# A change to a kernel

A Trainium2 kernel in raw Bass. Each change is traced through the code before it is run; then its result is given, and at the end why.

## The inputs

From the reference program:

~~~python
D_MODEL = 1024
BATCH = 1
SEQ = 256
DEPTH = 2
N_META = 16
BLOCK = 128
META_PAD = BLOCK - N_META
RMS_EPS = 1e-6
NEG_INF = -1e30
LRU_WIDTH = D_MODEL // 2
LRU_HEADS = 8
LRU_BLOCK_W = LRU_WIDTH // LRU_HEADS
CONV_W = 4
LRU_C = 8.0
ATT_HEADS = 8
ATT_KV_HEADS = 2
ATT_HEAD_DIM = 64
WINDOW = 128
ROPE_THETA = 500000.0
ROT_DIM = ATT_HEAD_DIM // 4
Q_WIDTH = ATT_HEADS * ATT_HEAD_DIM
KV_WIDTH = ATT_KV_HEADS * ATT_HEAD_DIM
AB_IN_WIDTH = 2 * LRU_WIDTH + Q_WIDTH + 2 * KV_WIDTH
AB_OUT_WIDTH = LRU_WIDTH + Q_WIDTH
SPLIT_AB = (LRU_WIDTH, 2 * LRU_WIDTH, 2 * LRU_WIDTH + Q_WIDTH, 2 * LRU_WIDTH + Q_WIDTH + KV_WIDTH)
RET_HEADS = 4
RET_QK_DIM = D_MODEL // RET_HEADS
RET_V_DIM = 2 * D_MODEL // RET_HEADS
RET_THETA = 10000.0
RET_IN_WIDTH = 6 * D_MODEL
SPLIT_RET = (D_MODEL, 2 * D_MODEL, 4 * D_MODEL)
D_FF = -(-8 * D_MODEL // (3 * 256)) * 256
F32 = jnp.float32
HEAD_DIM = 64
ROT_DIM_2 = HEAD_DIM // 4
DIFF_HEADS = 4
DIFF_VDIM = 2 * HEAD_DIM
SB_HEADS = 8
def setup_inputs(seed=0):
    out = dict(first_inputs(seed))
    for name, value in second_inputs(seed + 1).items():
        if name != "x":
            out[name + "_2"] = value
    return out
def setup_inputs(seed=0):
    import zlib
    import numpy as np
    out = dict(_drawn_inputs(seed))
    spreads = {}
    factors = {'mix_norm_ab': 2.922,
     'lru_b_a': 27.203,
     'lru_b_i': 8.0,
     'q_norm': 8.0,
     'k_norm': 8.0,
     'attn_sinks': 200.0,
     'lam_q1_2': 2.756,
     'diff_norm_g_2': 65.484,
     'g_ffn1_pre_2': 17.481,
     'g_ffn1_post_2': 109.022,
     'g_mix_post_2': 60.013,
     'g_ffn2_pre_2': 18.774,
     'g_ffn2_post_2': 139.637,
     'mix_norm_ret': 26.409,
     'ffn_norm': 5.404,
     'w_moba_o_2': 3.43,
     'g_mix_pre_2': 3.689}
    for name, (base, spread) in spreads.items():
        noise = np.random.default_rng([zlib.crc32(name.encode()), seed]).standard_normal(out[name].shape)
        drawn = base * np.exp(spread * noise) if base else spread * noise
        out[name] = __import__('jax').numpy.asarray(drawn.astype(out[name].dtype))
    for name, factor in factors.items():
        out[name] = (out[name] * factor).astype(out[name].dtype)
    return out
~~~

## The kernel

This version passes the check below. Parts that the changes do not touch are left out, as marked.

~~~python
import math
from contextlib import ExitStack
import numpy as np
import concourse.bass as bass
from concourse import mybir
F32 = mybir.dt.float32
F32R = mybir.dt.float32r
ALU = mybir.AluOpType
ACT = mybir.ActivationFunctionType
AX = mybir.AxisListType
P = 128
D = 1024
KT = D // P
META = 16
SEQ = 256
T1 = SEQ + META
T2 = SEQ
FF = 2816
NFF = FF // P
# ... lines 20 to 22 left out
SLOTS = 4
AHEAD = 2
CH = 2048
# ... lines 26 to 29 left out
TOK = [(0, META), (META, META + P), (META + P, T1)]
C_ID, C_TRI, C_ONE, C_PERM, C_NEGC, C_NEGT = (i * P for i in range(6))
# ... lines 32 to 35 left out
C_W = C_RC + 64
# ... lines 37 to 40 left out
G_MIX0, G_FFN, G_RET, G_CW, G_CB, G_BA, G_BI, G_LAM, G_QN, G_KN = 0, 8, 24, 32, 48, 52, 56, 60, 64, 65
NA = 66
G2 = NA
G_DG = G2 + 96
NB = 98
def tables():
# ... lines 47 to 49 left out
    row, col = a[:, None], a[None, :]
# ... lines 51 to 60 left out
    half = ROT // 2
# ... lines 62 to 107 left out
def build_program(nc, a):
    es = ExitStack()
    with es:
# ... lines 111 to 119 left out
        w_lo = place("w_lo", [P, SLOTS, CH], F32R, raw_at)
        w_hi, _ = new("w_hi", [P, SLOTS, CH], F32R)
        hT, _ = new("hT", [P, KT, T1])
        xn_hi, xn_at = new("xn_hi", [P, KT * T1], F32R)
        xn_lo, _ = new("xn_lo", [P, KT * T1], F32R)
        act_hi, a_at = new("act_hi", [P, NFF * T1], F32R)
        act_lo, _ = new("act_lo", [P, NFF * T1], F32R)
        _, y_at = new("Y", [P, 48 * T1])
        cst, _ = new("cst", [P, C_W])
        gcol, _ = new("gcol", [P, NA + NB])
        sacc, _ = new("sacc", [P, T1])
        std, _ = new("std", [P, T1])
        rstd, _ = new("rstd", [P, T1])
        hsq, _ = new("hsq", [P, 2, T1])
        misc, _ = new("misc", [P, 16])
        tokc, _ = new("tokc", [P, 16])
        rs1, _ = new("rs1", [P, 2, T1])
        mask_r, _ = new("mask_r", [P, 4, P], F32R)
# ... lines 138 to 150 left out
        x_nat, va, vb = layer_map(y_at, [("x_nat", [P, 3, D]), ("va", [P, P]), ("vb", [P, P])], y_end)
        out_sb, = layer_map(y_at, [("out_sb", [P, 2, D])], y_end)
        y0, e0, pt0, pts0, lru_w, c0, xsq, lamv, lamc = layer_map(y_at, [("y0", [P, 10, T1]), ("e0", [P, 8, 432]), ("pt0", [P, 4, 384]),
                                                           ("pts0", [P, T1]), ("lru_w", [P, 8, P]), ("c0", [P, M_W]), ("xsq", [P, D]), ("lamv", [P, 4, 2 * 64]), ("lamc", [P, 8])], y_end)
        xp, xc, la, li, lt, n0sq, vn0, rt0, rsw, kf, sm0, lam0, hr0, f0, hx0, dg, x3, sk8 = layer_map(
# ... lines 156 to 159 left out
        ssx, sdx, rx, r2x = (x3[:, n, :] for n in range(4))
        la2 = xp[:, :, 0:T1]
# ... lines 162 to 171 left out
        mo_hi, mo_lo = ([place(f"mo_{part}{x}", [P, 4 * T2], F32R, (qn_at, vn2_at, e2_at)[x] + q * 16 * T2) for x in range(3)]
                        for q, part in enumerate(("hi", "lo")))
        rsT = [rstd[:, 0:T1], rstd[:, 0:T2]]
# ... lines 175 to 177 left out
        ps = es.enter_context(nc.psum_tensor("banks", [P, 8 * 512], F32))
        def bank(b, n=1):
            return ps[:, b * 512:(b + n) * 512].rearrange("p (b c) -> p b c", c=512)
        ident, tri, ones = cst[:, C_ID:C_ID + P], cst[:, C_TRI:C_TRI + P], cst[:, C_ONE:C_ONE + P]
        perm, negc, negt = cst[:, C_PERM:C_PERM + P], cst[:, C_NEGC:C_NEGC + P], cst[:, C_NEGT:C_NEGT + P]
        ident_r, negc_r, negt_r, band_r = (mask_r[:, n, :] for n in range(4))
        sgn = cst[:, C_SGN:C_SGN + 384]
        eps_c, zero_c, one_c, qg8 = misc[:, 0:1], misc[:, 1:2], misc[:, 2:3], misc[:, 3:4]
        nlam = [misc[:, 4 + l:5 + l] for l in range(2)]
        sinks = misc[:, 8:16]
# ... lines 188 to 197 stand in the diff
            sem(name)
        raw_in = [S[f"raw{j}"] for j in range(4)]
        def chain(e, name):
            count = counts.setdefault(name, [0])
            def link(ins):
                count[0] += 1
                ins.then_inc(S[name], 1)
                e.wait_ge(S[name], count[0])
            return link
# ... lines 207 to 217 left out
        def load(e, n0, i, src, shape):
            if n0 >= SLOTS:
                e.wait_ge(S["pe_chunk"], n0 - SLOTS + 1 + 4 * i)
            kt, c = shape
            dst = raw[:, n0 % SLOTS, 0:kt * c].rearrange("p (k c) -> p k c", c=c)
            e.dma_start(dst, src).then_inc(raw_in[n0 % SLOTS], 16)
        def split_hi(n0, i):
            if n0 >= CHUNKS:
                return
            nc.scalar.wait_ge(raw_in[n0 % SLOTS], 16 * (n0 // SLOTS + 1) + 16 * i)
            if isinstance(i, int) and n0 in BOTH:
                nc.scalar.wait_ge(S[f"raw_up{BOTH.index(n0) % 2}"], 16 * (BOTH.index(n0) // 2 + 1))
            nc.scalar.activation(w_hi[:, n0 % SLOTS, :], raw[:, n0 % SLOTS, :], ACT.Copy).then_inc(S["w_hi"], 1)
        def split_lo(n0, i):
            if n0 >= CHUNKS:
                return
            nc.vector.wait_ge(S["w_hi"], n0 + 1 + 4 * i)
            nc.vector.tensor_tensor(w_lo[:, n0 % SLOTS, :], raw[:, n0 % SLOTS, :], w_hi[:, n0 % SLOTS, :].bitcast(F32),
                                    ALU.subtract).then_inc(S["w_lo"], 1)
# ... lines 237 to 242 left out
        def pe_narrow(e, n0, i, k0, t, first=None, halves=(0, 1)):
            e.wait_ge(S["w_lo"], n0 + 1 + 4 * i)
# ... lines 245 to 252 left out
            if 1 in halves:
                last.then_inc(S["pe_chunk"], 1)
        def pe_wide(e, n0, k, chunks, xh, xl, t, xt0=0, i=0, ready=None, free=None, order=range(8)):
            e.wait_ge(S["w_lo"], n0 + 1 + 4 * i)
            for m in order:
# ... lines 258 to 270 left out
                if k == chunks - 1 and m != 7:
                    last.then_inc(S["pe_tile"], 1)
            last.then_inc(S["pe_chunk"], 1)
        def wait_tile(e, w, m):
            name = WIDE[w]
            if m < 7:
                e.wait_ge(S["pe_tile"], 7 * w + m + 1)
            else:
                e.wait_ge(S["pe_chunk"], BASE[name] + dict(PLAN)[name])
        pe, act, dve, pool, sp = nc.tensor, nc.scalar, nc.vector, nc.gpsimd, nc.sync
# ... lines 281 to 288 left out
        def pool_sumsq(s, pi, t):
            for kt in range(KT):
                pool.wait_ge(S["hsq"], 8 * (pi - 1) + kt + 1)
                if kt == 0:
                    if s:
                        pool.wait_ge(S["stat"], s)
                    pool.tensor_copy(sacc[:, 0:t], hsq[:, 0, 0:t]).then_inc(S["hacc"], 1)
                else:
                    pool.wait_ge(S["hacc"], 8 * (pi - 1) + kt)
                    pool.tensor_tensor(sacc[:, 0:t], sacc[:, 0:t], hsq[:, kt % 2, 0:t], ALU.add).then_inc(S["hacc"], 1)
        def pe_stat(name, value, t):
            pe.wait_ge(S[name], value)
            pe.matmul(ps[:, 7 * 512:7 * 512 + t], ones, sacc[:, 0:t], start=True, stop=True).then_inc(S["stat"], 1)
        def act_std(s, t):
            act.wait_ge(S["stat"], s + 1)
            act.activation(std[:, 0:t], ps[:, 7 * 512:7 * 512 + t], ACT.Sqrt, bias=eps_c, scale=1.0 / D).then_inc(S["std"], 1)
        def dve_rstd(s, t):
            dve.wait_ge(S["std"], s + 1)
            dve.reciprocal(rstd[:, 0:t], std[:, 0:t]).then_inc(S["rstd"], 1)
            dve.wait_ge(S["rstd"], s + 1)
        def act_fill(pi, g0, base, off, t):
            for kt in range(KT):
                act.wait_ge(S["h_ready"], 8 * pi + kt + 1)
                if kt == 6:
                    act.wait_ge(S["pe_chunk"], base)
                act.activation(xn_hi[:, kt * t:(kt + 1) * t], hv(kt, off, t), ACT.Copy,
                               scale=gcol[:, g0 + kt:g0 + kt + 1]).then_inc(S["xh"], 1)
                if pi > 1 or kt >= 2:
                    act.wait_ge(S["hacc"], 8 * (pi - 1) + kt - 1)
                act.activation(hsq[:, kt % 2, 0:t], hv(kt, off, t), ACT.Square).then_inc(S["hsq"], 1)
        def dve_fill(f, kt, g0, off, t):
            dve.wait_ge(S["xh"], 8 * f + kt + 1)
            c = slice(kt * t, (kt + 1) * t)
            dve.scalar_tensor_tensor(out=xn_lo[:, c], in0=hv(kt, off, t), scalar=gcol[:, g0 + kt:g0 + kt + 1],
                                     in1=xn_hi[:, c].bitcast(F32), op0=ALU.mult, op1=ALU.subtract).then_inc(S["xl"], 1)
        def dve_residual(w, fill=None):
            for m in range(KT):
                wait_tile(dve, w, m)
                dve.tensor_tensor(hT[:, m, :], hT[:, m, :], ps[:, m * 512:m * 512 + T1], ALU.add).then_inc(S["h_ready"], 1)
# ... lines 328 to 344 left out
        def fill_wait(f, kt, tb):
            if f == 2:
                pe.wait_ge(S["xl"], 8 * 4 + kt + 1)
            else:
                pe.wait_ge(S["x2l"], 16 * (3 * ((f - 2) // 2) + 2 * (f % 2) - 1) + 8 * tb + kt + 1)
# ... lines 350 to 356 left out
        def pe_turn(j, tb, b):
            for half, done in enumerate(("yva", "yvd")):
# ... lines 359 to 363 left out
                ins.then_inc(S["yT"], 1)
        def pe_xffn(f, j):
            fi, base, dn = f - 2, BASE[f"gu{f}"], BASE[f"dn{f}"]
            def quarter(n0, u, q, tb, fill):
                b, slot = ring(f, u) + tb, n0 % SLOTS
                pe.wait_ge(S["w_lo"], n0 + 1)
# ... lines 370 to 419 left out
            a0, _, a1, _ = down_banks(f)
# ... lines 421 to 520 left out
        def act_post(j, banks, g0, ahead=None):
# ... lines 522 to 554 left out
        def dve_post(j, banks, turned, gy, g0, ahead=None):
            def leave(tb):
                a = banks[tb] * 512
                dve.wait_ge(S["ymm"] if tb == 0 else S["pe_chunk"], j + 1 if tb == 0 else POST_END[j])
                dve.wait_ge(S["yst"], 2 * j + tb + 1)
                dve.reciprocal(yrstd[:, tb:tb + 1], ystd[:, tb:tb + 1]).then_inc(S["yrs"], 1)
                dve.wait_ge(S["yrs"], 2 * j + tb + 1)
                dve.tensor_scalar(ysb[:, tb, 512:1024], ps[:, a:a + 512], yrstd[:, tb:tb + 1], None, ALU.mult).then_inc(S["yvd"], 1)
            def add(kt, tb):
                dve.wait_ge(S["yT"], 4 * j + 2 * tb + kt // 4 + 1)
                b = turned[2 * tb + kt // 4] * 512 + (kt % 4) * P
                dve.scalar_tensor_tensor(out=hcol(kt, tb), in0=ps[:, b:b + P], scalar=gcol[:, gy + kt:gy + kt + 1], in1=hcol(kt, tb),
                                         op0=ALU.mult, op1=ALU.add).then_inc(S["h2"], 1)
            def fill_lo(kt, tb):
                if g0 is None:
                    return
                dve.wait_ge(S["x2h"], 16 * j + 8 * tb + kt + 1)
                dve.scalar_tensor_tensor(out=tok(xn_lo, kt, tb), in0=hcol(kt, tb), scalar=gcol[:, g0 + kt:g0 + kt + 1],
                                         in1=tok(xn_hi, kt, tb).bitcast(F32), op0=ALU.mult, op1=ALU.subtract).then_inc(S["x2l"], 1)
# ... lines 574 to 588 left out
        def pool_fill(j, s):
            pool.wait_ge(S["x2l"], 16 * j + 16)
            pool.wait_ge(S["sq2"], 4 * j + 4)
            pool.tensor_tensor(sq4[:, :, 0:512], sq4[:, :, 0:512], sq4[:, :, 512:1024], ALU.add).then_inc(S["sa2"], 1)
            pool.wait_ge(S["sa2"], 3 * j + 1)
            pool.tensor_tensor(sq4[:, :, 0:256], sq4[:, :, 0:256], sq4[:, :, 256:512], ALU.add).then_inc(S["sa2"], 1)
            pool.wait_ge(S["sa2"], 3 * j + 2)
            pool.wait_ge(S["stat"], s)
            pool.tensor_tensor(sacc[:, 0:T2].rearrange("p (n t) -> p n t", t=P), sq4[:, :, 0:128], sq4[:, :, 128:256],
                               ALU.add).then_inc(S["sa2"], 1)
        def sp_xffn(f, w_gate, w_up, w_dn):
# ... lines 600 to 606 left out
            for q in range(2):
                n0 = base + 20 + q
                sp.wait_ge(S["pe_chunk"], n0 - SLOTS + 1)
                both = raw[:, n0 % SLOTS, :].rearrange("p (k c) -> p k c", c=512)
                sp.dma_start(both[:, :, 0:256], gv[:, 4 * q:4 * q + 4, 2560:2816]).then_inc(raw_in[n0 % SLOTS], 16)
                sp.dma_start(both[:, :, 256:512], uv[:, 4 * q:4 * q + 4, 2560:2816]).then_inc(S[f"raw_up{q}"], 16)
# ... lines 613 to 632 left out
        def dve_ffn(f, s, t):
            rs = rstd[:, 0:t]
            def gu(n0, i, k0):
# ... lines 636 to 641 left out
                if k0 % 2 == 0:
                    if c >= 2:
                        dve.wait_ge(S["al"], NPAIR * f + c - 1 + 2 * i)
                    dve.wait_ge(S["pe_chunk"], n0 + 1 + 4 * i)
                    dve.tensor_tensor(g, bank(0, 2)[:, :, 0:t], rep(rs, 2, t), ALU.mult).then_inc(S["g1"], 1)
                else:
                    dve.wait_ge(S["pe_chunk"], n0 + 1 + 4 * i)
# ... lines 649 to 671 left out
        def pool_ffn(f, t):
            rs = rep(rstd[:, 0:t], 2, t)
            def pair(c, i):
# ... lines 675 to 685 left out
                pool.tensor_tensor(lo, g, hi.bitcast(F32), ALU.subtract).then_inc(S["al"], 1)
# ... lines 687 to 707 left out
        va_rows = [(G_MIX0, a["mix_norm_ab"], 8), (G_FFN, a["ffn_norm"], 16), (G_RET, a["mix_norm_ret"], 8),
                   (G_CW, a["lru_conv_w"][0], 16), (G_CB, a["lru_conv_b"], 4), (G_BA, a["lru_b_a"].rearrange("a h w -> a (h w)"), 4),
                   (G_BI, a["lru_b_i"].rearrange("a h w -> a (h w)"), 4), (G_LAM, a["lru_lambda"], 4)]
        vb_rows = [(16 * n, a[g], 16) for n, g in enumerate(
# ... lines 712 to 717 left out
        def sp_in0(k):
            n0 = BASE["in0"] + k
            if n0 >= SLOTS:
                sp.wait_ge(S["pe_chunk"], n0 - SLOTS + 1)
            dst = raw[:, n0 % SLOTS, :].rearrange("p (k c) -> p k c", c=256)
            if k in (3, 5):
                v = a["ab_w_in"][0].rearrange("(k p) c -> p k c", p=P)
                for n in range(4):
                    m, kv = n // 2, n % 2
                    c = 1024 + 256 * kv + 64 * (k - 3) + 64 * m
                    sp.dma_start(dst[:, :, 64 * n:64 * n + 64], v[:, :, c:c + 64]).then_inc(S["raw_q" if k == 3 else "raw_r"] if n else raw_in[n0 % SLOTS], 16)
            elif k == 0:
                sp.dma_start(dst[:, 0:4, :], in0_cols(k)[:, 0:4, :]).then_inc(raw_in[n0 % SLOTS], 16)
                sp.dma_start(dst[:, 4:8, :], in0_cols(k)[:, 4:8, :]).then_inc(S["raw_h"], 16)
            else:
# ... lines 733 to 741 stand in the diff
            for row, src, rows in vb_rows:
                sp.dma_start(vb[row:row + rows, :], src.rearrange("l (k p) -> (l k) p", p=P)).then_inc(S["in_vb"], 16)
            for k in range(2, 7):
                sp_in0(k)
# ... lines 746 to 756 stand in the diff
                act.wait_ge(landed, 16)
                c = slice(1024 * half, 1024 * half + 1024)
# ... lines 759 to 777 stand in the diff
            pool.dma_start(c0[:, :], tab_m).then_inc(S["in_lru"], 16)
            pool.wait_ge(S["memz"], 2)
            for n, name in enumerate(("lru_w_a", "lru_w_i")):
                for half in range(2):
# ... lines 782 to 788 stand in the diff
            pool.wait_ge(S["in_lru"], 16 * 10)
# ... lines 790 to 806 stand in the diff
            link(dve.memset(misc[:, 0:1], EPS))
            link(dve.memset(misc[:, 2:3], 1.0))
            link(dve.memset(hr0[:, :, :], 1.0))
            link(dve.memset(sm0[:, :, :, :], 0.0))
            dve.memset(ssx, 1.0).then_inc(S["memd"], 1)
            def token_tile(kt):
                dve.wait_ge(S["xT"], kt + 1)
                dve.tensor_copy(hT[:, kt, :], ps[:, kt * 512:kt * 512 + T1]).then_inc(S["h_ready"], 1)
            def first_lo(half, name, done):
# ... lines 816 to 833 stand in the diff
            for n, (lo, hi) in enumerate(TOK):
                ins = dve.tensor_scalar(dg[0:hi - lo, n, 0:hi - lo], ident[0:hi - lo, 0:hi - lo], rx[0:hi - lo, n:n + 1], None, ALU.mult)
            ins.then_inc(S["dgr"], 1)
            dve.wait_ge(S["vecT"], 2)
            dve.tensor_copy(gcol[:, NA:NA + NB], ps[:, 7 * 512:7 * 512 + NB]).then_inc(S["gains"], 1)
            dve.wait_ge(S["gains"], 2)
            for n in (1, 5):
                c = gcol[:, G2 + 16 * n:G2 + 16 * n + 16]
                link(dve.tensor_scalar(c, c, 0.5, None, ALU.mult))
            for l in range(2):
                c = gcol[:, G_DG + l:G_DG + l + 1]
                link(dve.tensor_scalar(c, c, 1.0 - LAM_INIT[l], None, ALU.mult))
        Q0T, KRT, VT = 4, 8, 9
        TCOLS = ((0, 16, META), (16, 160, P), (160, 432, P))
        GROUP_BANKS = ((4, 5, 6, 7), (0, 1, 2, 3))
        def sp_in(name, w, peel, loops, tail):
            v = w.rearrange("(k p) c -> p k c", p=P)
            def narrow(n0, i, k0):
                src = v[:, :, k0 * 256:k0 * 256 + 256] if isinstance(i, int) else v[:, :, bass.ds(k0 * 256 + i * 1024, 256)]
                load(sp, n0, i, src, (KT, 256))
            sweep(sp, BASE[name], 0, peel, loops, tail, narrow)
        def sp_out0():
# ... lines 856 to 859 left out
            for k in range(2, 4):
                n0 = base + k
                sp.wait_ge(S["pe_chunk"], n0 - SLOTS + 1)
                for kv, landed in enumerate((raw_in[n0 % SLOTS], S[f"raw_up{k - 2}"])):
                    r = 512 + 256 * kv + 128 * (k - 2)
                    dst = raw[64 * kv:64 * kv + 64, n0 % SLOTS, :].rearrange("p (j c) -> p j c", c=D)
                    sp.dma_start(dst, w[r:r + 128, :].rearrange("(j d) c -> d j c", d=64)).then_inc(landed, 16)
# ... lines 867 to 873 left out
        def pe_l0():
            base = BASE["in0"]
            def half(k, m):
                n0, slot = base + k, (base + k) % SLOTS
                pe.wait_ge(S["w_lo"], n0 + 1)
                out = ps[:, (2 * (k % 2) + m) * 512:(2 * (k % 2) + m) * 512 + T1]
                for kt in range(KT):
                    w = slice(kt * 256 + m * P, kt * 256 + (m + 1) * P)
                    wh, wl = w_hi[:, slot, w], w_lo[:, slot, w]
                    xh, xl = xn_hi[:, kt * T1:(kt + 1) * T1], xn_lo[:, kt * T1:(kt + 1) * T1]
                    pe.matmul(out, wh, xh, start=(kt == 0), stop=False)
                    pe.matmul(out, wh, xl, start=False, stop=False)
                    last = pe.matmul(out, wl, xh, start=False, stop=(kt == KT - 1))
                if m:
                    last.then_inc(S["pe_chunk"], 1)
# ... lines 889 to 893 left out
            def squares(j0, j1, at, first):
# ... lines 895 to 901 left out
                ins.then_inc(S["sqm0"], 1)
            def gates(kt):
                pe.wait_ge(S["xcd"], kt + 1)
                if kt >= 2:
                    pe.wait_ge(S["lru_r"], kt - 1)
                b = (4 + 2 * (kt % 2)) * 512
                mm(ps[:, b:b + T1], lru_w[:, kt, :], xc[:, kt, :], True, True)
                mm(ps[:, b + 512:b + 512 + T1], lru_w[:, 4 + kt, :], xc[:, kt, :], True, True).then_inc(S["gate_mm"], 1)
            def scores(g):
# ... lines 911 to 928 left out
                ins.then_inc(S["sc0"], 1)
            def turn_p(g):
# ... lines 931 to 936 left out
                for s in range(4):
                    e, r = e0[:, 4 * g + s, :], slice(32 * s, 32 * s + 32)
                    mm(ps[r, bs[0] + 384:bs[0] + 512], e[:, 16:48], ident, True)
                    mm(ps[r, bs[1] + 384:bs[1] + 512], e[:, 160:192], ident, True)
                    ins = mm(ps[r, bs[2] + 384:bs[2] + 400], e[0:META, 0:32], ident[0:META, 0:META], True, True)
                ins.then_inc(S["tr0"], 1)
            def attend(g):
                pe.wait_ge(S["ptd"], g + 1)
                pe.wait_ge(S["pta"], g + 1)
                pe.wait_ge(S["vn0"], 1)
                for pair in range(2):
                    b = GROUP_BANKS[g][pair] * 512
                    for step in range(3):
                        for kv in range(2):
                            s = 2 * pair + kv
                            out, vc = ps[64 * kv:64 * kv + 64, b:b + T1], slice(64 * kv, 64 * kv + 64)
                            r = slice(32 * s, 32 * s + META)
                            if step == 0:
                                mm(out, vn0[r, 0, vc], pts0[r, :], True)
                            elif step == 1:
                                mm(out[:, META:T1], vn0[:, 1, vc], pt0[:, s, 0:256])
                            else:
                                ins = mm(out[:, META + P:T1], vn0[:, 2, vc], pt0[:, s, 256:384], False, True)
                ins.then_inc(S["pv0"], 1)
# ... lines 961 to 974 stand in the diff
            for n in (1, 2, 0):
                lo, hi = TOK[n]
                ins = mm(ps[:, 7 * 512 + lo:7 * 512 + hi], ones[0:hi - lo, :], dg[0:hi - lo, n, 0:hi - lo], n == 1, n == 0)
            ins.then_inc(S["rbc"], 1)
            half(1, 1)
            pe.wait_ge(S["ed"], 1)
            half(2, 0)
            half(2, 1)
            pe.wait_ge(S["in_lru"], 16 * 10)
            gates(0)
            pe.wait_ge(S["rcp0"], 1)
            gates(1)
            pe.wait_ge(S["ed"], 2)
            half(3, 0)
            gates(2)
            gates(3)
            half(3, 1)
            pe.wait_ge(S["lru_r"], 4)
            pe.wait_ge(S["ea"], 1)
            pe.wait_ge(S["ed"], 3)
            swap((KRT,), 4).then_inc(S["perm0"], 1)
            squares(4, 5, 6 * 512, True)
            for s in range(4):
# ... lines 998 to 1004 stand in the diff
            pe.wait_ge(S["kd0"], 1)
            swap((Q0T, Q0T + 1), 4).then_inc(S["perm0"], 1)
            pe.wait_ge(S["hrs"], 1)
            squares(0, 2, 6 * 512, True)
            half(4, 1)
            pe.wait_ge(S["kd0"], 2)
# ... lines 1011 to 1020 stand in the diff
            half(5, 1)
            pe.wait_ge(S["ed"], 4)
            half(6, 0)
            pe.wait_ge(S["ed"], 6)
            swap((Q0T + 2, Q0T + 3), 2).then_inc(S["perm0"], 1)
            pe.wait_ge(S["ea"], 3)
# ... lines 1027 to 1033 stand in the diff
            out0 = BASE["out0"]
            def out(k, ms):
                n0, slot = out0 + k, (out0 + k) % SLOTS
                pe.wait_ge(S["w_lo"], n0 + 1)
                if k < 2:
                    pe.wait_ge(S["yrnn"], 1)
                else:
                    pe.wait_ge(S["xcat_l"], k - 1)
                for m in ms:
# ... lines 1043 to 1045 left out
                    for j in range(2):
                        c, w = (2 * k + j) * T1, slice(j * D + m * P, j * D + (m + 1) * P)
                        xh, xl = xn_hi[:, c:c + T1], xn_lo[:, c:c + T1]
                        pe.matmul(o, w_hi[:, slot, w], xh, start=(k == 0 and j == 0), stop=False)
                        pe.matmul(o, w_hi[:, slot, w], xl, start=False, stop=False)
                        last = pe.matmul(o, w_lo[:, slot, w], xh, start=False, stop=(k == 3 and j == 1))
                    if k == 3 and m < 7:
                        last.then_inc(S["pe_tile"], 1)
# ... lines 1054 to 1060 left out
            out(0, (2, 3, 0, 1)).then_inc(S["pe_chunk"], 1)
            out(1, (2, 3, 0, 1)).then_inc(S["pe_chunk"], 1)
            for m in range(4):
                last = out(2, (m,))
                if m == 3:
                    last.then_inc(S["pe_chunk"], 1)
                out(3, (m,))
            out(3, (4, 5, 6, 7)).then_inc(S["pe_chunk"], 1)
        def dve_l0():
            link = chain(dve, "chain_dve")
            base, out0 = BASE["in0"], BASE["out0"]
            rs2, rs1t = rep(rsT[0], 2, T1), rstd[:, 0:T1]
            def conv(kt):
                w = lambda j: gcol[:, G_CW + 4 * j + kt:G_CW + 4 * j + kt + 1]
                x = xc[:, kt, :]
                link(dve.tensor_scalar(x, xp[:, kt, 0:T1], w(0), gcol[:, G_CB + kt:G_CB + kt + 1], ALU.mult, ALU.add))
                for j in range(1, 4):
                    ins = dve.scalar_tensor_tensor(out=x, in0=xp[:, kt, j:j + T1], scalar=w(j), in1=x, op0=ALU.mult, op1=ALU.add)
                    if j < 3:
                        link(ins)
                    else:
                        ins.then_inc(S["xcd"], 1)
            def chunk_out(k, dst):
                dve.wait_ge(S["pe_chunk"], base + k + 1)
                dve.tensor_tensor(dst, bank(2 * (k % 2), 2)[:, :, 0:T1], rs2, ALU.mult).then_inc(S["ed"], 1)
            def factors(q, c0_, c1_):
                dve.wait_ge(S["hrs"], q)
                x = f0[:, :, c0_:c1_]
                link(dve.reciprocal(x, hr0[:, :, c0_:c1_]))
                return link(dve.tensor_tensor(x, x, rx.unsqueeze(2).to_broadcast([P, 3, c1_ - c0_]), ALU.mult))
# ... lines 1091 to 1103 stand in the diff
                for n, (lo, hi, m) in enumerate(TCOLS):
                    ins = dve.tensor_reduce(slots4(sm0[0:m, 0, n, :], g), v[0:m, :, :, lo:hi], AX.X, ALU.max)
                link(ins)
                h = slice(4 * g, 4 * g + 4)
                sk = sk8[:, h].unsqueeze(1).to_broadcast([P, 3, 4])
                link(dve.tensor_tensor(sm0[:, 0, :, h], sm0[:, 0, :, h], f0[:, :, h], ALU.mult))
                link(dve.tensor_tensor(sm0[:, 0, :, h], sm0[:, 0, :, h], sk, ALU.max))
                link(dve.tensor_scalar(sm0[:, 1, :, h], sm0[:, 0, :, h], -1.0, None, ALU.mult))
                dve.tensor_tensor(sm0[:, 3, :, h], sm0[:, 1, :, h], sk, ALU.add).then_inc(S["mx0"], 1)
            def normalise(g):
                dve.wait_ge(S["ex0"], g + 1)
                h = slice(4 * g, 4 * g + 4)
                link(dve.tensor_tensor(sm0[:, 2, :, h], sm0[:, 2, :, h], sm0[:, 3, :, h], ALU.add))
                link(dve.reciprocal(sm0[:, 4, :, h], sm0[:, 2, :, h]))
                for n, (lo, hi, m) in enumerate(TCOLS):
                    e = e0[0:m, h, lo:hi]
                    dve.tensor_tensor(e, e, sm0[0:m, 4, n, h].unsqueeze(2).to_broadcast([m, 4, hi - lo]), ALU.mult).then_inc(S["pr0"], 1)
            def turned(g):
                dve.wait_ge(S["pta"], g + 1)
                dve.tensor_copy(pt0[:, :, :], bank(GROUP_BANKS[g][0], 4)[:, :, 0:384]).then_inc(S["ptd"], 1)
            def heads_lo(g):
                dve.wait_ge(S["xcat_h"], 1 + g)
                at0, b = (4 + 2 * g) * T1, GROUP_BANKS[g][0]
                dve.tensor_tensor(tiles(xn_lo[:, at0:at0 + 2 * T1], T1), bank(b, 2)[:, :, 0:T1],
                                  tiles(xn_hi[:, at0:at0 + 2 * T1], T1).bitcast(F32), ALU.subtract).then_inc(S["xcat_l"], 1)
            split_lo(base + 2, 0)
            dve.wait_ge(S["memz"], 1)
            dve.wait_ge(S["rcp0"], 1)
            chunk_out(0, xp[:, 0:2, 3:3 + T1])
            dve.wait_ge(S["ed"], 1)
            conv(0)
            conv(1)
            dve.wait_ge(S["lru_i"], 1)
            link(dve.tensor_scalar(lam0[:, 2, :], lam0[:, 1, :], 2.0, None, ALU.add))
            dve.reciprocal(lam0[:, 2, :], lam0[:, 2, :]).then_inc(S["lru_s"], 1)
            chunk_out(1, xp[:, 2:4, 3:3 + T1])
            split_lo(base + 3, 0)
            dve.wait_ge(S["ed"], 2)
            conv(2)
            conv(3)
            dve.wait_ge(S["pe_chunk"], base + 3)
            dve.tensor_tensor(y0[:, VT, :], ps[:, 512:512 + T1], rs1t, ALU.mult).then_inc(S["ed"], 1)
            split_lo(base + 4, 0)
            dve.wait_ge(S["in_lru"], 16 * 10)
            link(dve.tensor_copy(sk8.rearrange("p (t k) -> p t k", k=2), sinks.rearrange("p (k t) -> p t k", t=4)))
            for l in range(2):
                for n in range(2):
                    q, k = lamv[:, 2 * n, 64 * l:64 * l + 64], lamv[:, 2 * n + 1, 64 * l:64 * l + 64]
                    dve.tensor_tensor_reduce(q, q, k, 1.0, 0.0, ALU.mult, ALU.add,
                                             lamc[:, 2 * l + n:2 * l + n + 1]).then_inc(S["lamd"], 1)
            dve.wait_ge(S["perm0"], 1)
            link(dve.tensor_tensor(rsw[:, 0, :], ps[:, 2048:2048 + T1], cst[:, C_SIN:C_SIN + T1], ALU.mult))
            dve.wait_ge(S["rc0"], 1)
            dve.tensor_tensor(kf[:, :], rt0[:, 4, :], rsw[:, 0, :], ALU.add).then_inc(S["kd0"], 1)
            factors(1, 8, 10)
# ... lines 1159 to 1178 stand in the diff
            split_lo(out0, 0)
            for kt in range(4):
                ins = dve.tensor_tensor_scan(xc[:, kt, :], la[:, kt, :], lt[:, kt, :], 0.0, ALU.mult, ALU.add)
            link(ins)
            normalise(0)
            chunk_out(6, y0[:, 2:4, :])
            rope_q(1)
            factors(3, 4, 8)
            dve.wait_ge(S["gelu"], 1)
            dve.tensor_tensor(lt[:, :, :], xc[:, :, :], y0[:, 0:4, :], ALU.mult).then_inc(S["scan"], 1)
            turned(0)
            dve.wait_ge(S["yrnh"], 1)
            dve.tensor_tensor(tiles(xn_lo[:, 0:4 * T1], T1), lt[:, :, :], tiles(xn_hi[:, 0:4 * T1], T1).bitcast(F32),
                              ALU.subtract).then_inc(S["yrnn"], 1)
# ... lines 1193 to 1207 left out
        def act_l0():
# ... lines 1209 to 1211 left out
            def heads_std(q, j0, j1, at):
                act.wait_ge(S["sqm0"], q)
# ... lines 1214 to 1218 left out
                ins.then_inc(S["hrs"], 1)
# ... lines 1220 to 1229 left out
            def turned_meta(g):
# ... lines 1231 to 1234 left out
                act.activation(pts0[:, 0:META], ps[:, c:c + META], ACT.Copy).then_inc(S["pta"], 1)
            def heads_hi(g):
                act.wait_ge(S["pv0"], g + 1)
                at0, b = (4 + 2 * g) * T1, GROUP_BANKS[g][0]
                act.activation(tiles(xn_hi[:, at0:at0 + 2 * T1], T1), bank(b, 2)[:, :, 0:T1], ACT.Copy).then_inc(S["xcat_h"], 1)
            split_hi(base + 2, 0)
            act.wait_ge(S["rbc"], 1)
            act.activation(rstd[:, 0:T1], ps[:, 7 * 512:7 * 512 + T1], ACT.Copy).then_inc(S["rcp0"], 1)
            link(act.activation(ee, gcol[:, G_LAM:G_LAM + 4], ACT.Abs))
            act.activation(ee, ee, ACT.Exp, scale=-1.0).then_inc(S["lru_i"], 1)
            act.wait_ge(S["raw_q"], 48)
            split_hi(base + 3, 0)
            split_hi(base + 4, 0)
            act.wait_ge(S["pe_chunk"], base + 3)
            act.activation(y0[:, KRT, :], ps[:, 0:T1], ACT.Copy, scale=gcol[:, G_KN:G_KN + 1])
            act.activation(n0sq[:, 4, :], ps[:, 0:T1], ACT.Square).then_inc(S["ea"], 1)
            for kt in range(4):
                act.wait_ge(S["gate_mm"], kt + 1)
                b = (4 + 2 * (kt % 2)) * 512
                act.activation(la[:, kt, :], ps[:, b:b + T1], ACT.Sigmoid, bias=gcol[:, G_BA + kt:G_BA + kt + 1])
                act.activation(li[:, kt, :], ps[:, b + 512:b + 512 + T1], ACT.Sigmoid,
                               bias=gcol[:, G_BI + kt:G_BI + kt + 1]).then_inc(S["lru_r"], 1)
            act.wait_ge(S["lru_a"], 1)
            act.wait_ge(S["lru_r"], 4)
            for kt in range(4):
                act.activation(lt[:, kt, :], la[:, kt, :], ACT.Tanh, scale=lam0[:, 0, kt:kt + 1])
            act.wait_ge(S["pe_chunk"], base + 4)
# ... lines 1262 to 1268 stand in the diff
            heads_std(2, 0, 2, 6 * 512)
            split_hi(base + 6, 0)
            act.wait_ge(S["lamd"], 4)
            act.activation(lamc[:, 4:8], lamc[:, 0:4], ACT.Exp).then_inc(S["lamd"], 1)
# ... lines 1273 to 1281 stand in the diff
            split_hi(out0 + 1, 0)
            act.wait_ge(S["ed"], 7)
            act.activation(y0[:, 0:4, :], y0[:, 0:4, :], ACT.Gelu_apprx_tanh).then_inc(S["gelu"], 1)
            turned_meta(0)
            act.wait_ge(S["scan"], 1)
            act.activation(tiles(xn_hi[:, 0:4 * T1], T1), lt[:, :, :], ACT.Copy).then_inc(S["yrnh"], 1)
            split_hi(out0 + 2, 0)
            heads_hi(0)
# ... lines 1290 to 1296 left out
        def pool_l0():
            link = chain(pool, "chain_pool")
            lam, ee, s_, s2, p_ = (lam0[:, n, :] for n in range(5))
            pool.wait_ge(S["lru_s"], 1)
            link(pool.tensor_tensor(s_, ee, s_, ALU.mult))
            link(pool.tensor_tensor(s2, s_, s_, ALU.mult))
            link(pool.tensor_scalar(p_, s2, 1.0 / 17, 1.0 / 15, ALU.mult, ALU.add))
# ... lines 1304 to 1310 left out
            pool.tensor_scalar(lam, lam, -8.0, None, ALU.mult).then_inc(S["lru_a"], 1)
            pool.wait_ge(S["in_cst"], 16)
            for n, (src, t0, t1, i0) in enumerate((("ea", KRT, KRT + 1, 4), ("ea", Q0T, Q0T + 2, 0), ("ed", Q0T + 2, Q0T + 4, 2))):
                if n == 2:
                    pool.wait_ge(S["ed"], 5)
                    pool.tensor_tensor(n0sq[:, 2:4, :], rsw[:, :, :], rsw[:, :, :], ALU.mult).then_inc(S["ea"], 1)
                pool.wait_ge(S[src], (1, 2, 6)[n])
                pool.tensor_tensor(rt0[:, i0:i0 + t1 - t0, :], y0[:, t0:t1, :], rep(cst[:, C_COS:C_COS + T1], t1 - t0, T1),
                                   ALU.mult).then_inc(S["rc0"], 1)
                if n == 1:
                    pool.wait_ge(S["lru_r"], 4)
                    pool.wait_ge(S["xcd"], 4)
                    pool.tensor_tensor(li[:, :, :], li[:, :, :], xc[:, :, :], ALU.mult).then_inc(S["lru_b"], 1)
# ... lines 1324 to 1388 left out
        def dve_l1():
            link = chain(dve, "chain_dve")
            base = BASE["in1"]
            def leave_chunk(n0, i, k0):
                dve.wait_ge(S["pe_chunk"], n0 + 1 + 4 * i)
# ... lines 1394 to 1407 left out
            def decay(h):
# ... lines 1409 to 1412 left out
                dve.tensor_tensor(pz1[0:META, h % 2, :], ps[0:META, 2560:2560 + T1],
                                  rtab[0:META, R_D0 + T1 * h:R_D0 + T1 * (h + 1)], ALU.mult).then_inc(S["rpt"], 1)
# ... lines 1415 to 1441 left out
        def rope1(e, v, ta, tb, link, done):
            x1, x2 = (v.rearrange("p (h two) t -> p two h t", two=2)[:, n] for n in range(2))
            cos, sin = rep(rtab[:, R_COS:R_COS + T1], 4, T1), rep(rtab[:, R_SIN:R_SIN + T1], 4, T1)
            def first():
                e.wait_ge(S["in_ret"], 16)
                e.wait_ge(S["evac"], EVB["in1"] + 8)
                link(e.tensor_tensor(ta, x1, cos, ALU.mult))
            return [first,
# ... lines 1450 to 1453 left out
                    lambda: e.tensor_tensor(x2, x2, tb, ALU.add).then_inc(S[done], 1)]
# ... lines 1455 to 2013 left out
        def _(e):
# ... lines 2015 to 2030 left out
        def _(e):
# ... lines 2032 to 2048 left out
        def _(e):
# ... lines 2050 to 2066 left out
        def _(e):
# ... lines 2068 to 2086 left out
        def _(e):
# ... lines 2088 to 2115 left out
~~~

## The check

Each version is built for the chip and then run in the instruction-level simulator with its race detector on. The run must end, and the outputs must be finite and agree with the reference within bounds. A version can fail by a data race, a semaphore race, a deadlock, NaN or inf, wrong values, a read of memory that it has not written, or a refusal by the build. The simulator fills memory that was never written with NaN and refuses most reads of bytes that still belong to an earlier tile.

## Change 1, to the kernel above

~~~diff
--- before.py
+++ after.py
@@ -188,10 +188,10 @@
         S = {}
         def sem(name):
             S[name] = es.enter_context(nc.semaphore(name))
-        for name in """in_x in_va in_vb memd xsd dgr rbc rcp0 ed ea hrs kd0 ropeq0 ptd pta yrnh raw_q raw_r raw_h w_h0 w_l0 lru_s in_cst in_lru in_ret out_dram raw0 raw1 raw2 raw3 w_hi w_lo pe_chunk pe_tile h_ready stat std rstd
+        for name in """in_x in_x2 in_va in_vb memd xsd dgr rbc rcp0 ed ea hrs kd0 ptd pta yrnh raw_q raw_r raw_h w_h0 w_l0 lru_s in_cst in_lru in_ret out_dram raw0 raw1 raw2 raw3 w_hi w_lo pe_chunk pe_tile h_ready stat std rstd
             xh xl g1 silu silur act ah al evac hsq hacc
-            raw_up0 raw_up1 gmm gsil gact gT fh fl ymm ysq yst yrs yva yvd yT h2 x2h x2l sq2 sa2 vecT gains xT memz masks hb0 xcd gate_mm
-            lru_r lru_i lru_a lru_t lru_m lru_b scan gelu yrnn sqm0 perm0 rc0 vt0 vn0 sc0
+            raw_up0 raw_up1 gmm gsil gact gT fh fl ymm ysq yst yrs yva yvd yT h2 x2h x2l sq2 sa2 vecT gains xT memz masks xcd gate_mm
+            lru_r lru_i lru_a lru_m lru_b scan gelu yrnn sqm0 perm0 rc0 vn0 sc0
             mx0 ex0 pr0 tr0 pv0 xcat_h xcat_l retsil ropeq ropek vtr vnc rsc rpt rpv rcp rsq rsm rstdr ron rog rog_hi
             fcopy_act sc2 mxh mxl sig qs8 mgm qev qrp qtr qcp vev gev wmm mg mga mpc mtr mx2 ex2 pr2 tr2 ptc2 pv2 ov2 sb1 sb2 sbe sbw dsq dsm
             dstd dnorm m_hi m_lo chain_dve chain_pool chain_act lamd fint fcopy""".split():
@@ -733,9 +733,12 @@
                 sp.dma_start(dst, in0_cols(k)).then_inc(raw_in[n0 % SLOTS], 16)
         def sp_start():
             sp.dma_start(cst[:, 0:P], tab_c[:, 0:P]).then_inc(S["in_x"], 16)
-            sp.dma_start(x_nat[0:META, 0, :], a["meta_tokens"]).then_inc(S["in_x"], 16)
             sp.dma_start(x_nat[:, 1, :], a["x"][0][0:P, :]).then_inc(S["in_x"], 16)
-            sp.dma_start(x_nat[:, 2, :], a["x"][0][P:2 * P, :]).then_inc(S["in_x"], 16)
+            sp.dma_start(x_nat[:, 2, :], a["x"][0][P:2 * P, :]).then_inc(S["in_x2"], 16)
+            sp.dma_start(x_nat[0:META, 0, :], a["meta_tokens"]).then_inc(S["in_x2"], 16)
+            for row, name in ((G_QN, "q_norm"), (G_KN, "k_norm")):
+                for half in range(2):
+                    sp.dma_start(va[row:row + 1, half * 64:half * 64 + 64], a[name]).then_inc(S["in_va"], 16)
             sp_in0(0)
             sp_in0(1)
             sp.dma_start(cst[:, P:C_W], tab_c[:, P:C_W]).then_inc(S["in_cst"], 16)
@@ -746,11 +749,8 @@
         def act_start():
             for row, src, rows in va_rows:
                 act.dma_start(va[row:row + rows, :], src.rearrange("l (k p) -> (l k) p", p=P)).then_inc(S["in_va"], 16)
-            for row, name in ((G_QN, "q_norm"), (G_KN, "k_norm")):
-                for half in range(2):
-                    act.dma_start(va[row:row + 1, half * 64:half * 64 + 64], a[name]).then_inc(S["in_va"], 16)
             def fill_hi(kt):
-                act.wait_ge(S["h_ready"], kt + 1)
+                act.wait_ge(S["xT"], kt + 1)
                 act.activation(xn_hi[:, kt * T1:(kt + 1) * T1], ps[:, kt * 512:kt * 512 + T1], ACT.Copy,
                                scale=gcol[:, G_MIX0 + kt:G_MIX0 + kt + 1]).then_inc(S["xh"], 1)
             def first_hi(half, landed, done):
@@ -759,19 +759,24 @@
                 act.activation(w_hi[:, 0, c], raw[:, 0, c], ACT.Copy).then_inc(S[done], 1)
             link = chain(act, "chain_act")
             act.wait_ge(S["memd"], 2)
-            act.wait_ge(S["in_x"], 64)
-            for n, (lo, hi) in enumerate(TOK):
-                link(act.activation(xsq[0:hi - lo, :], x_nat[0:hi - lo, n, :], ACT.Square, accum_out=ssx[0:hi - lo, n:n + 1]))
-            first_hi(0, raw_in[0], "w_h0")
+            act.activation(misc[:, 6:7], one_c, ACT.Sqrt)
             act.wait_ge(S["gains"], 1)
             for kt in range(KT):
                 fill_hi(kt)
+                if kt == 2:
+                    first_hi(0, raw_in[0], "w_h0")
             first_hi(1, S["raw_h"], "w_hi")
             split_hi(1, 0)
+            act.wait_ge(S["in_x"], 32)
+            act.wait_ge(S["in_x2"], 32)
+            for n, (lo, hi) in enumerate(TOK):
+                link(act.activation(xsq[0:hi - lo, :], x_nat[0:hi - lo, n, :], ACT.Square, accum_out=ssx[0:hi - lo, n:n + 1]))
             act.activation(sdx, ssx, ACT.Sqrt, bias=eps_c, scale=1.0 / D).then_inc(S["xsd"], 1)
         def pool_start():
             pool.memset(xp[:, :, 0:3], 0.0).then_inc(S["memz"], 1)
             pool.memset(lru_w[:, :, :], 0.0).then_inc(S["memz"], 1)
+            pool.wait_ge(S["in_x"], 32)
+            pool.wait_ge(S["in_x2"], 32)
             for n, name in enumerate(("lam_q1_2", "lam_k1_2", "lam_q2_2", "lam_k2_2")):
                 pool.dma_start(lamv[:, n, :], a[name].rearrange("l d -> (l d)").partition_broadcast(P)).then_inc(S["in_lru"], 16)
             pool.dma_start(sinks, a["attn_sinks"].rearrange("l d -> (l d)").partition_broadcast(P)).then_inc(S["in_lru"], 16)
@@ -782,7 +787,6 @@
                     src = a[name][0].rearrange("(k two) i j -> two i k j", two=2)[half]
                     pool.dma_start(lru_w[half * 64:half * 64 + 64, 4 * n:4 * n + 4, half * 64:half * 64 + 64],
                                   src).then_inc(S["in_lru"], 16)
-            pool.wait_ge(S["in_x"], 64)
             pool.wait_ge(S["in_cst"], 16)
             for n, c in enumerate((C_ID, C_NEGC, C_NEGT)):
                 pool.tensor_copy(mask_r[:, n, :], cst[:, c:c + P]).then_inc(S["masks"], 1)
@@ -790,17 +794,23 @@
             pool.tensor_copy(band_r, c0[:, M_BAND:M_BAND + P]).then_inc(S["masks"], 1)
         def pe_start():
             pe.wait_ge(S["memd"], 1)
-            for _ in range(8):
+            for _ in range(4):
                 pe.matmul(ps[:, 7 * 512:7 * 512 + 256], hsq[:, 0, 0:P], hsq[:, 0, 0:256], start=True, stop=True)
-            pe.wait_ge(S["in_x"], 64)
+            def turn_tile(kt, n):
+                lo, hi = TOK[n]
+                b = kt * 512
+                return pe.transpose(ps[:, b + lo:b + hi], x_nat[0:hi - lo, n, kt * P:(kt + 1) * P], ident[0:hi - lo, 0:hi - lo])
+            pe.wait_ge(S["in_x"], 32)
             for kt in range(KT):
-                b = kt * 512
-                for n, (lo, hi) in enumerate(TOK):
-                    m = hi - lo
-                    ins = pe.transpose(ps[:, b + lo:b + hi], x_nat[0:m, n, kt * P:(kt + 1) * P], ident[0:m, 0:m])
-                ins.then_inc(S["xT"], 1)
+                turn_tile(kt, 1)
             pe.wait_ge(S["in_va"], 16 * (len(va_rows) + 4))
             pe.transpose(ps[:, 7 * 512 + 288:7 * 512 + 288 + NA], va[0:NA, :], ident[0:NA, 0:NA]).then_inc(S["vecT"], 1)
+            pe.wait_ge(S["in_x2"], 32)
+            for kt in range(KT):
+                if kt == KT - 1:
+                    pe.wait_ge(S["gains"], 1)
+                turn_tile(kt, 2)
+                turn_tile(kt, 0).then_inc(S["xT"], 1)
         def dve_start():
             link = chain(dve, "chain_dve")
             dve.memset(hsq[:, :, :], 0.0).then_inc(S["memd"], 1)
@@ -816,18 +826,29 @@
                 dve.wait_ge(S[name], 1)
                 c = slice(1024 * half, 1024 * half + 1024)
                 dve.tensor_tensor(w_lo[:, 0, c], raw[:, 0, c], w_hi[:, 0, c].bitcast(F32), ALU.subtract).then_inc(S[done], 1)
-            for kt in range(KT - 1):
-                token_tile(kt)
+            def first_fill(kt):
+                dve.wait_ge(S["xh"], kt + 1)
+                c = slice(kt * T1, (kt + 1) * T1)
+                dve.scalar_tensor_tensor(out=xn_lo[:, c], in0=ps[:, kt * 512:kt * 512 + T1], scalar=gcol[:, G_MIX0 + kt:G_MIX0 + kt + 1],
+                                         in1=xn_hi[:, c].bitcast(F32), op0=ALU.mult, op1=ALU.subtract).then_inc(S["xl"], 1)
             dve.wait_ge(S["vecT"], 1)
             dve.tensor_copy(gcol[:, 0:NA], ps[:, 7 * 512 + 288:7 * 512 + 288 + NA]).then_inc(S["gains"], 1)
-            token_tile(KT - 1)
             dve.wait_ge(S["gains"], 1)
             link(dve.tensor_scalar(qg8, gcol[:, G_QN:G_QN + 1], 0.125, None, ALU.mult))
+            for kt in range(2):
+                first_fill(kt)
+                token_tile(kt)
             first_lo(0, "w_h0", "w_l0")
-            for kt in range(KT):
-                dve_fill(0, kt, G_MIX0, 0, T1)
+            for kt in range(2, 5):
+                first_fill(kt)
             first_lo(1, "w_hi", "w_lo")
+            for kt in range(5, KT):
+                first_fill(kt)
+            for kt in (2, 3):
+                token_tile(kt)
             split_lo(1, 0)
+            for kt in range(4, KT):
+                token_tile(kt)
             dve.wait_ge(S["xsd"], 1)
             link(dve.reciprocal(rx, sdx))
             link(dve.scalar_tensor_tensor(out=r2x, in0=rx, scalar=1.0 / 64, in1=rx, op0=ALU.mult, op1=ALU.mult))
@@ -961,14 +982,18 @@
             for kt in range(KT):
                 if kt in (0, 4):
                     pe.wait_ge(S["w_lo" if kt else "w_l0"], 1)
-                pe.wait_ge(S["xl"], max(kt + 1, 2))
+                pe.wait_ge(S["xl"], kt + 1)
+                if kt == 0:
+                    pe.wait_ge(S["h_ready"], 2)
                 for m in range(2):
                     last = product(pe, m, 0, kt * 256 + m * P, xn_hi[:, kt * T1:(kt + 1) * T1], xn_lo[:, kt * T1:(kt + 1) * T1],
                                    T1, kt == 0, kt == KT - 1)
             last.then_inc(S["pe_chunk"], 1)
+            pe.wait_ge(S["h_ready"], 4)
+            half(1, 0)
+            pe.wait_ge(S["h_ready"], KT)
             pe.wait_ge(S["in_vb"], 16 * len(vb_rows))
             pe.transpose(ps[:, 7 * 512:7 * 512 + NB], vb[0:NB, :], ident[0:NB, 0:NB]).then_inc(S["vecT"], 1)
-            half(1, 0)
             pe.wait_ge(S["dgr"], 1)
             pe.wait_ge(S["gains"], 2)
             pe.wait_ge(S["in_cst"], 16)
@@ -998,7 +1023,7 @@
                 mm(ps[32 * s:32 * s + 32, 5 * 512:5 * 512 + P], y0[:, VT, 0:32], ident, True)
             for n in (1, 2):
                 ins = pe.transpose(ps[:, 5 * 512 + n * P:5 * 512 + (n + 1) * P], y0[:, VT, TOK[n][0]:TOK[n][1]], ident)
-            ins.then_inc(S["vt0"], 1)
+            ins.then_inc(S["perm0"], 1)
             half(4, 0)
             pe.wait_ge(S["ea"], 2)
             pe.wait_ge(S["vn0"], 1)
@@ -1011,10 +1036,9 @@
             for n in (1, 2, 0):
                 lo, hi = TOK[n]
                 ins = mm(ps[:, 7 * 512 + lo:7 * 512 + hi], hx0[0:hi - lo, n, :], ident[0:hi - lo, 0:hi - lo], n == 1, n == 0)
-            ins.then_inc(S["hb0"], 1)
+            ins.then_inc(S["rbc"], 1)
             half(5, 0)
-            pe.wait_ge(S["ropeq0"], 1)
-            pe.wait_ge(S["kd0"], 3)
+            pe.wait_ge(S["kd0"], 4)
             pe.wait_ge(S["hrs"], 2)
             pe.wait_ge(S["masks"], 4)
             scores(0)
@@ -1027,7 +1051,7 @@
             squares(2, 4, 3 * 512 + 288, False)
             half(6, 1)
             turn_p(0)
-            pe.wait_ge(S["ropeq0"], 2)
+            pe.wait_ge(S["kd0"], 5)
             pe.wait_ge(S["ed"], 7)
             scores(1)
             attend(0)
@@ -1091,13 +1115,13 @@
             def rope_q(g):
                 b = (4, 2)[g] * 512
                 q = y0[:, Q0T + 2 * g:Q0T + 2 * g + 2, :]
-                dve.wait_ge(S["perm0"], 2 + g)
+                dve.wait_ge(S["perm0"], 3 + g)
                 if g:
                     dve.wait_ge(S["hrs"], 3)
                 link(dve.tensor_tensor(rsw[:, :, :], ps[:, b:b + 1024].rearrange("p (n c) -> p n c", c=512)[:, :, 0:T1],
                                        rep(cst[:, C_SIN:C_SIN + T1], 2, T1), ALU.mult))
                 dve.wait_ge(S["rc0"], 2 + g)
-                dve.tensor_tensor(q, rt0[:, 2 * g:2 * g + 2, :], rsw[:, :, :], ALU.add).then_inc(S["ropeq0"], 1)
+                dve.tensor_tensor(q, rt0[:, 2 * g:2 * g + 2, :], rsw[:, :, :], ALU.add).then_inc(S["kd0"], 1)
             def maxima(g):
                 dve.wait_ge(S["sc0"], g + 1)
                 v = group_view(g)
@@ -1159,20 +1183,20 @@
             dve.tensor_copy(hx0.rearrange("p n (k d) -> p n k d", d=64), f0[:, :, 8:10].unsqueeze(3).to_broadcast([P, 3, 2, 64])).then_inc(S["kd0"], 1)
             rope_q(0)
             split_lo(base + 5, 0)
-            dve.wait_ge(S["hb0"], 1)
+            dve.wait_ge(S["rbc"], 2)
             dve.wait_ge(S["kd0"], 1)
             dve.tensor_tensor(kf[:, :], kf[:, :], ps[:, 7 * 512:7 * 512 + T1], ALU.mult).then_inc(S["kd0"], 1)
             chunk_out(4, y0[:, 0:2, :])
             factors(2, 0, 4)
             split_lo(base + 6, 0)
-            dve.wait_ge(S["lru_t"], 1)
+            dve.wait_ge(S["lru_m"], 1)
             dve.scalar_tensor_tensor(out=lt[:, :, :], in0=la2, scalar=1.0, in1=lt[:, :, :], op0=ALU.add, op1=ALU.mult).then_inc(S["lru_m"], 1)
             maxima(0)
             dve.wait_ge(S["pe_chunk"], base + 6)
             dve.tensor_copy(rsw[:, :, :], bank(2, 2)[:, :, 0:T1]).then_inc(S["ed"], 1)
             dve.wait_ge(S["ed"], 5)
             dve.tensor_scalar(y0[:, Q0T + 2:Q0T + 4, :], rsw[:, :, :], qg8, None, ALU.mult).then_inc(S["ed"], 1)
-            dve.wait_ge(S["lru_m"], 2)
+            dve.wait_ge(S["lru_m"], 3)
             link(dve.memset(lt[:, :, 0:1], 1.0))
             dve.wait_ge(S["lru_b"], 1)
             link(dve.tensor_tensor(lt[:, :, :], lt[:, :, :], li[:, :, :], ALU.mult))
@@ -1262,7 +1286,7 @@
             act.activation(y0[:, Q0T:Q0T + 2, :], bank(2, 2)[:, :, 0:T1], ACT.Copy, scale=qg8)
             act.activation(n0sq[:, 0:2, :], bank(2, 2)[:, :, 0:T1], ACT.Square).then_inc(S["ea"], 1)
             heads_std(1, 4, 5, 6 * 512)
-            act.wait_ge(S["vt0"], 1)
+            act.wait_ge(S["perm0"], 2)
             act.activation(vn0[:, :, :], ps[:, 5 * 512:5 * 512 + 3 * P].rearrange("p (n c) -> p n c", c=P), ACT.Copy).then_inc(S["vn0"], 1)
             act.wait_ge(S["raw_r"], 48)
             split_hi(base + 5, 0)
@@ -1273,9 +1297,9 @@
             for kt in range(4):
                 ins = act.activation(la[:, kt, :], la[:, kt, :], ACT.Exp, scale=lam0[:, 0, kt:kt + 1])
             link(ins)
-            act.activation(la2, la[:, :, :], ACT.Square).then_inc(S["lru_t"], 1)
+            act.activation(la2, la[:, :, :], ACT.Square).then_inc(S["lru_m"], 1)
             split_hi(out0, 0)
-            act.wait_ge(S["lru_m"], 1)
+            act.wait_ge(S["lru_m"], 2)
             act.activation(lt[:, :, :], lt[:, :, :], ACT.Sqrt, scale=-1.0).then_inc(S["lru_m"], 1)
             exponentials(0)
             heads_std(3, 2, 4, 3 * 512 + 288)
~~~

### Trace

1. The hunks, in order.
- Semaphores: `in_x2` added; `ropeq0`, `hb0`, `lru_t`, `vt0` removed.
- `sp_start`: `in_x` carries `ident` and `x_nat[:,1]` (32); `in_x2` carries `x_nat[:,2]` and meta (32); four norm DMAs move to SP on `in_va`.
- `act_start`: `fill_hi` waits `xT` instead of `h_ready`; new Sqrt into `misc[:,6:7]`; squares move last.
- `pool_start`: the `in_x` waits move forward.
- `pe_start`: 4 warm-ups; transposes reordered around the `va` transpose; banks 0-7.
- `dve_start`: `first_fill` reads PSUM bank kt; `token_tile` after it.
- `pe_l0` head: `xl`, `h_ready` 2, 4, 8 waits.
- Merges: `vt0` into `perm0`, `hb0` into `rbc`, `ropeq0` into `kd0`, `lru_t` into `lru_m`.

2. DMA counts. Waits on `in_x` and `in_x2` are 32, the full count of two DMAs each. `in_va` still totals 8 + 4 = 12 DMAs, wait `16 * (len(va_rows) + 4)` = 192, the full count, now fed from two HWDGE queues. Rows 64 and 65 of `va` are disjoint from rows 0-63. The Trainium skill, DMA: Bandwidth & Descriptors, warns about partial counts on a shared semaphore; none of these waits is partial.

3. The new Sqrt. `one_c` is written by `link(dve.memset(misc[:, 2:3], 1.0))` before the `ssx` memset that raises `memd` to 2 (the `hsq` memset gave 1). `act.wait_ge(S["memd"], 2)` precedes the read. Column 6 lies outside `nlam` (4, 5) and `sinks` (8-15). The value is 1.0.

4. Start-up banks. PE writes bank 7 (tile 1, kt 7; `va` at columns 288-353), raises `vecT`, then writes banks 0-6 while DVE copies `gcol` out of bank 7. Could the kt 7 transposes meet that read? `pe.wait_ge(S["gains"], 1)` at `kt == KT - 1` orders them after it. The warm-ups write bank 7 columns 0-255 earlier on the same queue. The Trainium skill, TensorE: Matmul & The Clock Gate, states that matmuls start and end in program order, so `xT` = kt+1 covers all three tiles of bank kt. Each transpose clears bits only; the data of the other tiles stays.

5. ACT against DVE on bank kt. ACT reads bank kt after `xT` ≥ kt+1 and raises `xh`. `first_fill(kt)` waits `xh` ≥ kt+1, and every `token_tile(kt)` follows `first_fill(kt)` on DVE: kt 0, 1 directly, kt 2, 3 after `first_fill(7)`, kt 4-7 later. ACT reads each bank once, so the two never overlap. `first_fill` has one PSUM tensor input; `in1` and the scalar are SBUF at partition 0. `gcol` is read on DVE after `dve.wait_ge(S["gains"], 1)`. `hT` was a plain copy of the bank, so `xn_lo` is unchanged in value.

6. PE overwriting banks. Chunk 0 writes banks m = 0, 1 (body of `product` left out; `chunk_out(0)` reads `bank(0, 2)`). At kt 0, `h_ready` ≥ 2 means both fills and copies of banks 0, 1 are done, and `xh` ≥ 2 lies behind them. `half(1, 0)` writes bank 2 after `h_ready` ≥ 4. The `vb` transpose into bank 7 follows `h_ready` ≥ 8, as do `half(1, 1)` (bank 3) and `gates` (banks 4-7). `h_ready` counts in kt order 0..7, total 8 as before.

7. Deadlock? DVE order: fills 0, 1, `w_h0` (ACT after `fill_hi(2)`), fills 2-4, `w_hi` ≥ 1 (ACT after `fill_hi(7)`, needing `xT` 8, needing `gains` 1, already raised), fills 5-7. PE at kt 4 waits `w_lo` 1, raised before fill 5; kt 7 waits `xl` 8. `split_lo(1, 0)` needs `w_hi` 2 from `split_hi(1, 0)`, which waits on a DMA only. `xsd` follows the squares, which wait on DMAs. Each wait has a producer that does not depend on its waiter.

8. Moved squares. `x_nat`, `va`, `vb` share the `y_at` area with `y0`, `e0`, `xsq` and others. `x_nat` is 3072 floats, `va`, `vb` end at 3328; `y0` is 2720, `e0` ends at 6176, so `lru_w`, `c0`, `xsq`, `lamv` lie beyond, assuming sequential placement (`layer_map` is left out). First `y0` writes: ACT and DVE after `pe_chunk` ≥ base+3, behind `dgr`, behind `xsd`, which follows the linked squares. Pool's `mask_r` copy of `ident` still follows `in_x` ≥ 32.

9. `perm0`, all raised by PE: swap K (1), V transposes (2), swap Q0 (3), swap Q2 (4). DVE waits 1, ACT waits 2, `rope_q` waits 3, 4. One in-order producer; counts match.

10. `rbc`: PE raises 1 (rstd broadcast), then 2 (`hx0` broadcast). ACT waits 1, DVE waits 2. The second increment follows `pe.wait_ge(S["rcp0"], 1)`, so ACT's wait has passed.

11. `kd0`, all raised by DVE: `kf` add (1), `hx0` copy (2), `rope_q(0)` (3), `kf` multiply (4), `rope_q(1)` (5). PE waits 1, 2, 4, 5. Can 2 be met by the wrong pair? The Trainium skill, PSUM — Partial Sum Buffer, gives VectorE a strict FIFO queue with increments on completion. Further, increment 3 needs `perm0` 3, issued after PE's wait on 1; increment 4 needs `rbc` 2, issued after PE's wait on 2; increment 5 needs `perm0` 4, after PE's wait on 4. `dve.wait_ge(S["kd0"], 1)` is already met and still orders the `kf` read after its write. Wait 4 covers both the rope and `kf`, as the old pair did.

12. `lru_m`: ACT Square (1), DVE waits 1 and raises 2, ACT waits 2 and raises 3, DVE waits 3. Two engines increment, but each increment sits behind the wait for the previous one, so every value has one cause.

13. Removed waits. `pe.wait_ge(S["in_x"], 64)` becomes two waits, each before its tiles: tile 1 and `ident` after `in_x` 32, tiles 2 and 0 after `in_x2` 32. `max(kt + 1, 2)` guarded bank 1; `h_ready` 2 replaces it. `dve_fill(0, …)` raised `xl` 8 times; `first_fill` raises it 8 times, so later offsets hold. The last kt ≥ 1 trips wait `xl` kt+1, which also covers `xn_hi`.

14. Weighing. No step reached a fault. The riskiest new access is the kt 7 pair of transposes into bank 7 beside the `gcol` copy, closed by `pe.wait_ge(S["gains"], 1)`; next, `half(1, 0)` over bank 2, closed by `pe.wait_ge(S["h_ready"], 4)`. The residual risk lies in the merged semaphores and in left-out lines that may use them. The forecast is a pass.

Verdict before the run: it passes the check (chance of passing: 80 in 100).

### Result

The version passed the check. It also gave the right result on a Trainium2 chip.

## Why change 1 passed

A near version failed with a data race:

~~~text
PsumBankConflict: PSUM bank conflict (core 0): DVE READ(banks) and the earlier PE WRITE(banks) both use PSUM bank 7, partitions 0-31, and nothing orders them: the earlier instruction is PE instruction #28 and engine DVE is only synchronized with PE instructions through #13.
Prior Instruction I-962 :  PE Matmult out=[dt.float32@banks_set+3728:[[4096, 128], [1, 128]]] in=[dt.float32@cst_58_set:[[1760, 128], [1, 128]], dt.float32@x_nat_73_set+2944:[[3072, 128], [1, 128]]] start_tensor_calc=True stop_tensor_calc=True is_transpose=True tile_size=(128, 128) tile_position=(0, 0) 
[cut]
~~~

From that version to this one:

~~~diff
--- before.py
+++ after.py
@@ -760,5 +760,5 @@
             link = chain(act, "chain_act")
             act.wait_ge(S["memd"], 2)
-            act.activation(sdx, ssx, ACT.Sqrt)
+            act.activation(misc[:, 6:7], one_c, ACT.Sqrt)
             act.wait_ge(S["gains"], 1)
             for kt in range(KT):
@@ -808,4 +808,6 @@
             pe.wait_ge(S["in_x2"], 32)
             for kt in range(KT):
+                if kt == KT - 1:
+                    pe.wait_ge(S["gains"], 1)
                 turn_tile(kt, 2)
                 turn_tile(kt, 0).then_inc(S["xT"], 1)
~~~

The weak place is PSUM bank 7 in `pe_start`. The `va` transpose puts the gains at `7 * 512 + 288`, and DVE copies them into `gcol` after `vecT` ≥ 1. The change moves tiles 2 and 0 behind that transpose, so at kt 7 TensorE writes bank 7 again: columns 144-271, then 0-15.

The columns differ from 288-353, but two engines on one bank × quadrant collide even at disjoint columns, and the message applies that rule: it names bank 7, partitions 0-31. The lines `if kt == KT - 1:` and `pe.wait_ge(S["gains"], 1)` hold both writes until the copy completes.

The near version lacks them. In its message, output offset 3728 is 7·512 + 144 and input offset 2944 is 2·1024 + 7·128, so I-962 is `turn_tile(7, 2)`. Counting 4 warm-ups and 8 transposes, the `va` transpose is #13; 14 more transposes make `turn_tile(7, 2)` #28. The DVE instruction is cut from the message, but synchronization through #13 is `vecT` ≥ 1, and the `gcol` copy is the only DVE read of bank 7 behind that wait alone. The other line that differs, the ScalarE Sqrt, touches no PSUM.

Before the change the `va` transpose came after every token transpose, so `vecT` covered them all.

The trace in hindsight. Step 4 decided it: it asked whether the kt 7 transposes could meet the `gcol` copy and closed the question with `pe.wait_ge(S["gains"], 1)`, the wait the near version lacks. Step 14 ranked that access first.

Step 6 inferred banks 0 and 1 from `chunk_out(0)`, with `product` left out. Step 8 assumed sequential placement in the unprinted `layer_map`. Step 7 used the increment on `w_hi` from `first_hi` as printed in the diff.

The pass and the chip run show that neither assumption hid a fault for these inputs, and they answer step 14's doubt about left-out lines using `perm0`, `rbc`, `kd0` or `lru_m`.

To carry over. When TensorE writes are reordered around one whose completion releases another engine's PSUM read, list every later write into that bank × quadrant, whatever its columns, and find the wait on the reader's completion in front of it.
